# A change to a kernel

A Trainium2 kernel in Tile. Each change is traced through the code before it is run; then its result is given, and at the end why.

## The inputs

From the reference program:

~~~python
D_MODEL = 1024
BATCH = 1
SEQ = 512
DEPTH = 1
HEAD_DIM = 64
RWKV_HEADS = 8
RWKV_WIDTH = RWKV_HEADS * HEAD_DIM
ATT_Q_HEADS = 8
ATT_KV_HEADS = 2
ATT_GROUP = ATT_Q_HEADS // ATT_KV_HEADS
ATT_WIDTH = ATT_Q_HEADS * HEAD_DIM
KV_WIDTH = ATT_KV_HEADS * HEAD_DIM
WINDOW = 128
BLOCK = 128
DECAY_LORA = 32
ICLR_LORA = 32
GATE_LORA = 96
D_FF = 2816
N_BRANCH = 2
RMS_EPS = 1e-6
GN_EPS = 64e-5
RWKV_COLS = 3 * RWKV_WIDTH + DECAY_LORA + ICLR_LORA + GATE_LORA
ATT_COLS = ATT_WIDTH + 2 * KV_WIDTH
GATE_COLS = N_BRANCH * D_MODEL
IN_COLS = RWKV_COLS + ATT_COLS + GATE_COLS
kernel_name = "rwkv7_swa_sink_macaron_hybrid"
_first_inputs = setup_inputs
_narrow_inputs = setup_inputs
~~~

The reference program's inputs, by name, type and shape:

~~~text
x: float32 [1, 512, 1024]
ffn1_norm: float32 [1, 1024]
ffn1_w_gate: float32 [1, 1024, 2816]
ffn1_w_up: float32 [1, 1024, 2816]
ffn1_w_down: float32 [1, 2816, 1024]
mix_norm: float32 [1, 1024]
w_in: float32 [1, 1024, 4512]
rwkv_mu: float32 [1, 1696]
rwkv_w0: float32 [1, 512]
rwkv_w_lora_up: float32 [1, 32, 512]
rwkv_a0: float32 [1, 512]
rwkv_a_lora_up: float32 [1, 32, 512]
rwkv_g_lora_up: float32 [1, 96, 512]
rwkv_k_k: float32 [1, 512]
rwkv_k_a: float32 [1, 512]
rwkv_r_k: float32 [1, 8, 64]
rwkv_ln_w: float32 [1, 512]
rwkv_ln_b: float32 [1, 512]
attn_q_norm: float32 [1, 64]
attn_k_norm: float32 [1, 64]
attn_sinks: float32 [1, 8]
w_branch_rwkv: float32 [1, 512, 1024]
w_branch_attn: float32 [1, 512, 1024]
w_out: float32 [1, 1024, 1024]
ffn2_norm: float32 [1, 1024]
ffn2_w_gate: float32 [1, 1024, 2816]
ffn2_w_up: float32 [1, 1024, 2816]
ffn2_w_down: float32 [1, 2816, 1024]
final_norm: float32 [1, 1024]
~~~

## The kernel

This version passes the check below. Parts that the changes do not touch are left out, as marked.

~~~python
from contextlib import ExitStack, contextmanager
import concourse.bass as bass
import concourse.tile as tile
from concourse import mybir
from concourse._compat import with_exitstack
from concourse.masks import make_identity
F32 = mybir.dt.float32
F32R = mybir.dt.float32r
U8 = mybir.dt.uint8
AF = mybir.ActivationFunctionType
ALU = mybir.AluOpType
AX = mybir.AxisListType
P = 128
T = 512
RW = 512
D = 1024
KT = D // P
DFF = 2816
FT = DFF // P
GROUPS = ((0, 8), (8, 8), (16, 6))
PAIRS = (set(range(2, 22, 2)), set(range(0, 22, 2)))
SUMS = (1, 1, 1, 1)
HT = T // 2
HD = 64
C = 64
NCH = T // C
NB = T // P
DECAY = 0.6065306597126334
RMS_EPS = 1e-6
GN_EPS = 64e-5
NEG = -1.0e30
PITCH = 4 * (16 * C + 16)
TINY = 1.0e-24
COL_R, COL_K, COL_V, COL_L = 0, 512, 1024, 1536
COL_Q, COL_AK, COL_AV, COL_GR, COL_GA = 1696, 2208, 2336, 2464, 3488
WU = 512
WB = {"a": (4, 4, 4), "b": (3, 3, 3)}
JOBS = ("k0 r0 v0 k1 r1 v1 K V q0 k2 r2 v2 q1 k3 r3 v3 q2 q3 "
        + " ".join([f"g{c}" for c in range(16)] + [f"b{c}" for c in range(8)])).split()
RATIO = 0.65
LUMP = 1280.0
XS = (1, 3, 5, 7)
LATE = 6
GEV = 0
AHEAD = 4
LOE = (1,)
WSUM = 1200.0
HOP = 900.0
class InOrder:
    def __init__(self, tc, engine):
        self.tc, self.engine = tc, engine
    def __getattr__(self, name):
        f = getattr(self.engine, name)
        return lambda *a, **k: self.tc.keep_in_program_order(f(*a, **k))
class Counted:
    def __init__(self, pe):
        self.pe, self.clock = pe, 0.0
    def matmul(self, out, lhsT, rhs, **k):
        self.pe.matmul(out, lhsT=lhsT, rhs=rhs, **k)
        self.clock += 4 * max(_free(lhsT) / 2, _free(rhs)) / 2.4
    def transpose(self, out, in_, ident):
        self.pe.transpose(out, in_, ident)
        self.clock += 2 * _free(in_) / 2.4
def interleave(lanes, pe, dense):
    ready = [0.0] * len(lanes)
    live = list(range(len(lanes)))
    credit = 0.0
    while live:
        i = next((i for i in live if ready[i] <= pe.clock), None)
        if i is None:
# ... lines 71 to 73 left out
        before = pe.clock
# ... lines 75 to 79 left out
        ready[i] = pe.clock + wait
        while credit >= LUMP:
            d = next(dense, 0.0)
            credit = credit - d if d else 0.0
def _free(a):
    n = 1
    for d in a.shape[1:]:
        n *= d
    return n
@with_exitstack
def hybrid_layer_kernel(
    ctx: ExitStack,
    tc: tile.TileContext,
    x, ffn1_norm, ffn1_w_gate, ffn1_w_up, ffn1_w_down, mix_norm, w_in,
    rwkv_mu, rwkv_w0, rwkv_w_lora_up, rwkv_a0, rwkv_a_lora_up, rwkv_g_lora_up,
    rwkv_k_k, rwkv_k_a, rwkv_r_k, rwkv_ln_w, rwkv_ln_b,
    attn_q_norm, attn_k_norm, attn_sinks,
    w_branch_rwkv, w_branch_attn, w_out,
    ffn2_norm, ffn2_w_gate, ffn2_w_up, ffn2_w_down, final_norm,
    out,
    dbg=None,
):
    nc = tc.nc
    v, s, g, pe, dma = nc.vector, nc.scalar, nc.gpsimd, nc.tensor, nc.sync
    ALLP = slice(0, P)
    const = ctx.enter_context(tc.tile_pool(name="const", bufs=1))
    big = ctx.enter_context(tc.tile_pool(name="big", bufs=1))
    wpool = ctx.enter_context(tc.tile_pool(name="wpool", bufs=4))
    gp = ctx.enter_context(tc.tile_pool(name="gp", bufs=1))
    dram = ctx.enter_context(tc.tile_pool(name="dram", bufs=1, space=bass.MemoryType.DRAM))
    cur = {}
    ps = ctx.enter_context(tc.tile_pool(name="ps", bufs=4, space=bass.MemoryType.PSUM))
    def debug(name, ap):
        if dbg is not None and name in dbg:
            dma.dma_start(out=dbg[name], in_=ap)
    BUFS = {"g": 10, "w": 10, "t": 4, "hl": 4, "sm": 2, "fs": 2, "pt": 2, "AR": 3, "UV": 2, "GT": 2, "X": 2, "Zq": 2, "GI": 2,
            "bv": 2, "qn": 2, "S": 3, "tb": 2, "gt": 1, "xt": 4, "th": 4, "tl": 4, "rq": 2, "rd": 2, "Z": 2, "YT": 2, "W": 2, "h": 16, "wx": 5, "mg": 16, "o": 2}
    def slot(tag="g", shape=(P, T), dtype=F32, name=None):
        pool = gp if tag in ("g", "t", "hl", "sm", "fs", "gt") else cur["x" if tag in ("xt", "th", "tl") else "p"]
        return pool.tile(list(shape), dtype, tag=tag, name=name or tag, bufs=BUFS.get(tag, 1))
    @contextmanager
    def phase(name, which="p"):
        with tc.tile_pool(name=name, bufs=1) as p_:
            cur[which] = p_
            yield
    def psmm(st="a"):
        return ps.tile([P, T], F32, tag="mm" + st, name="mm", bufs=1)
    def pssm(st="a"):
        return ps.tile([P, T], F32, tag="sm" + st, name="sm", bufs=3)
    def load_raw(src, nk, nc_, st):
        raw = wpool.tile([P, WU], F32, tag="wr" + st, name="wr", bufs=WB[st][0])
        dma.dma_start(out=raw[:, :nk * nc_].rearrange("p (k c) -> p k c", c=nc_), in_=src)
        return raw
    def split_w(raw, nk, nc_, st, e=None):
        n = nk * nc_
        nb = WB[st]
        hi = wpool.tile([P, WU], F32R, tag="wh" + st, name="wh", bufs=nb[1])
        lo = wpool.tile([P, WU], F32R, tag="wl" + st, name="wl", bufs=nb[2])
        s.copy(out=hi[:, :n], in_=raw[:, :n])
        (e or v).tensor_tensor(out=lo[:, :n], in0=raw[:, :n], in1=hi[:, :n].bitcast(F32), op=ALU.subtract)
        return (hi[:, :n].rearrange("p (k c) -> p k c", c=nc_),
                lo[:, :n].rearrange("p (k c) -> p k c", c=nc_))
    def load_cols(w, c0, ncols, k0=0, k1=KT, st="a", raws=None, e=None):
        r = []
        view = None if raws else w.rearrange("(k p) c -> p k c", p=P)
        step = WU // ncols
        for k in range(k0, k1, step):
            n = min(step, k1 - k)
            raw = raws.pop(0) if raws else load_raw(view[:, k:k + n, c0:c0 + ncols], n, ncols, st)
            hi, lo = split_w(raw, n, ncols, st, e)
            r += [(hi[:, i, :], lo[:, i, :]) for i in range(n)]
        return r
    def mm3(acc, lhs, rhs, first=True, last=True):
        n = len(lhs)
        for k in range(n):
            (ah, al), (bh, bl) = lhs[k], rhs[k]
            pe.matmul(acc, lhsT=ah, rhs=bh, start=(first and k == 0), stop=False)
            pe.matmul(acc, lhsT=ah, rhs=bl, start=False, stop=False)
            pe.matmul(acc, lhsT=al, rhs=bh, start=False, stop=(last and k == n - 1))
    def split(src, hi, lo):
        s.copy(out=hi, in_=src)
        v.tensor_tensor(out=lo, in0=src, in1=hi.bitcast(F32), op=ALU.subtract)
    ident = const.tile([P, P], F32, name="ident")
    make_identity(nc, ident)
    ones = const.tile([P, P], F32, name="ones")
# ... lines 165 to 169 left out
    bones = const.tile([P, P], F32R, name="bones")
    g.tensor_copy(out=bones, in_=bones_)
    eps_rms = const.tile([P, 1], F32, name="eps_rms")
# ... lines 173 to 177 left out
    fn1 = slot("fn1", (P, P))
    dma.dma_start(out=fn1[0:KT, :], in_=ffn1_norm[0].rearrange("(n p) -> n p", p=P))
    xtok = []
    first = {}
    def load_x(j):
        t_ = slot("xt", (P, NB, 2 * P))
        dma.dma_start(out=t_, in_=xv[:, :, j * 2 * P:(j + 1) * 2 * P])
        xtok.append(t_)
    def load_first(which, w, u, st):
        view = w.rearrange("(k p) c -> p k c", p=P)
        first.setdefault(which, []).append(load_raw(view[:, 4 * u:4 * u + 4, 0:P], 4, P, st))
    load_x(0)
    load_first("g", ffn1_w_gate[0], 0, "a")
    load_x(1)
    load_first("u", ffn1_w_up[0], 0, "b")
    load_x(2)
    load_x(3)
    load_first("g", ffn1_w_gate[0], 1, "a")
    load_first("u", ffn1_w_up[0], 1, "b")
    vps = pssm()
    pe.transpose(vps[:, 0:KT], fn1[0:KT, :], ident[0:KT, 0:KT])
    fn1c = const.tile([P, KT], F32, name="fn1c")
    v.tensor_copy(out=fn1c, in_=vps[:, 0:KT])
    xT = [slot("g", name="xT") for k in range(KT)]
    x1d = dram.tile([D, T], F32, name="x1d")
    xh = [big.tile([P, T], F32R, name=f"xh{k}") for k in range(KT)]
    xl = [big.tile([P, T], F32R, name=f"xl{k}") for k in range(KT)]
    xhl = list(zip(xh, xl))
    rs = big.tile([P, T], F32, name="rs")
    def gain_split(k, src, gcol):
        a = s.activation(xh[k], src, AF.Copy, scale=gcol)
        return a, v.scalar_tensor_tensor(out=xl[k], in0=src, scalar=gcol, in1=xh[k].bitcast(F32),
                                         op0=ALU.mult, op1=ALU.subtract)
    ssq_acc = {}
    def ssq_add(k, src, e=None):
        sq = slot("t")
        s.activation(sq, src, AF.Square)
        if k == 0:
            ssq_acc["t"] = sq
        else:
            o = slot("t")
            e = e or (v if k in (1, 3, 5, 7) else g)
            e.tensor_tensor(out=o, in0=ssq_acc["t"], in1=sq, op=ALU.add)
            ssq_acc["t"] = o
    def newton(var, y0, o, tag="t", add=None):
        t_ = slot(tag)
        s.activation(t_, y0, AF.Square)
        if add is None:
            v.tensor_tensor(out=t_, in0=var, in1=t_, op=ALU.mult)
        else:
            v.scalar_tensor_tensor(out=t_, in0=var, scalar=add, in1=t_, op0=ALU.add, op1=ALU.mult)
        v.scalar_tensor_tensor(out=o, in0=t_, scalar=-3.0, in1=y0, op0=ALU.add, op1=ALU.mult)
    def rs_finish():
        p_ = pssm()
        pe.matmul(p_, lhsT=ones, rhs=ssq_acc["t"], start=True, stop=True)
        var = slot("t")
        s.activation(var, p_, AF.Identity, scale=1.0 / D, bias=eps_rms)
        y0 = slot("t")
        s.activation(y0, var, AF.Abs_reciprocal_sqrt)
        m_ = slot("t")
        newton(var, y0, m_)
        v.tensor_scalar(out=rs, in0=m_, scalar1=-0.5, scalar2=None, op0=ALU.mult)
    pe, v, s = (InOrder(tc, e) for e in (nc.tensor, nc.vector, nc.scalar))
    pgu = [pssm("a"), pssm("b")]
    wgu = [[], []]
    def first_split(j):
        wgu[j] += load_cols(None, 0, P, 0, 4, st="ab"[j], raws=first["gu"[j]])
    def first_mm(k):
        for j in (0, 1):
            mm3(pgu[j], wgu[j][k:k + 1], xhl[k:k + 1], first=(k == 0), last=(k + 1 == KT))
    def keep(k, p_):
        if k in XS:
            s.copy(out=xT[k], in_=p_)
        else:
            v.tensor_copy(out=xT[k], in_=p_)
    kept = []
    for k in range(KT):
        p_ = (psmm if k % 4 < 2 else pssm)("ab"[k % 2])
        for b in range(NB):
            pe.transpose(p_[:, b * P:(b + 1) * P], xtok[k // 2][:, b, (k % 2) * P:(k % 2 + 1) * P], ident)
        started = gain_split(k, p_, fn1c[:, k:k + 1])
        if k in (0, 3):
            first_split(0)
# ... lines 261 to 263 left out
        else:
            kept.append((k, p_))
        if k > 1:
            first_mm(k - 2)
        if k == KT - 1:
            nextw = [load_cols(ffn1_w_gate[0], P, P), load_cols(ffn1_w_up[0], P, P, st="b")]
    for k, p_ in kept:
        keep(k, p_)
    for k in (KT - 2, KT - 1):
        first_mm(k)
    pe, v, s = nc.tensor, nc.vector, nc.scalar
    later = ExitStack()
    for i_ in started:
        later.enter_context(tc.issue_after(i_.ins))
    for k in range(KT):
        ssq_add(k, xT[k], v)
    rs_finish()
    cen = const.tile([P, HD], F32, name="cen")
# ... lines 282 to 284 left out
    gmask = const.tile([P, 6, C], F32, name="gmask")
    g.memset(gmask, 1.0)
    for h in (0, 1):
        sl = gmask[h * HD:(h + 1) * HD]
        for a_, op_ in ((0, ALU.is_gt), (1, ALU.is_gt), (2, ALU.is_ge), (3, ALU.is_ge)):
            g.affine_select(out=sl[:, a_, :], in_=sl[:, a_, :], compare_op=op_, fill=0.0,
                            base=0, channel_multiplier=-1, pattern=[[1, C]])
    mcur = const.tile([P, P], F32, name="mcur")
# ... lines 293 to 295 left out
    pprev = const.tile([P, P], U8, name="pprev")
# ... lines 297 to 301 left out
    negs = const.tile([P, 1], F32, name="negs")
    g.memset(negs, NEG)
    smask = const.tile([P, NCH, C], F32, name="smask")
    g.memset(smask, 1.0)
    g.memset(smask[:, :, 0:1], 0.0)
    ctiny = const.tile([P, 1], F32, name="ctiny")
    g.memset(ctiny, -TINY)
    ctiny2 = const.tile([P, 1], F32, name="ctiny2")
    g.memset(ctiny2, TINY)
    eps_gn = const.tile([P, 1], F32, name="eps_gn")
# ... lines 312 to 316 left out
    def add_rows(name, ap, n):
        nonlocal pos
        g.dma_start(out=vin[pos:pos + n, 0:ap.shape[-1]], in_=ap)
        rows[name] = pos
        pos += n
    add_rows("mix_norm", mix_norm[0].rearrange("(n p) -> n p", p=P), 8)
    add_rows("ffn2_norm", ffn2_norm[0].rearrange("(n p) -> n p", p=P), 8)
    add_rows("mu", rwkv_mu[0, 0:1664].rearrange("(n p) -> n p", p=P), 13)
    add_rows("mug", rwkv_mu[:, 1600:1696], 1)
    g.dma_start(out=vin[pos:pos + 1, :].rearrange("p (a b c) -> p a b c", a=2, b=2),
                in_=rwkv_mu[:, 1536:1600].rearrange("p (a c) -> p a c", a=2).unsqueeze(2).broadcast_to([1, 2, 2, 32]))
    pos += 1
    for nm, ap in (("w0", rwkv_w0), ("a0", rwkv_a0), ("k_k", rwkv_k_k), ("k_a", rwkv_k_a),
                   ("ln_w", rwkv_ln_w), ("ln_b", rwkv_ln_b)):
        add_rows(nm, ap[0].rearrange("(n p) -> n p", p=P), 4)
    add_rows("r_k", rwkv_r_k[0].rearrange("(n h) d -> n (h d)", h=2), 4)
    for nm, ap in (("qn", attn_q_norm), ("kn", attn_k_norm)):
        g.dma_start(out=vin[pos:pos + 1, 0:HD], in_=ap)
        g.dma_start(out=vin[pos:pos + 1, HD:P], in_=ap)
        rows[nm] = pos
        pos += 1
    NV = pos
    def block_sums(j, x0, x1, g0, g1):
        a_ = slot("xt", (P, 4, HT))
        t_ = slot("xt", (P, 4, HT))
        lo_, hi_ = slice(0, HT), slice(HT, T)
        v.tensor_tensor(out=a_[:, 0, :], in0=x0[:, hi_], in1=x0[:, lo_], op=ALU.subtract)
        v.tensor_tensor(out=a_[:, 1, :], in0=x1[:, hi_], in1=x1[:, lo_], op=ALU.subtract)
        s.activation(a_[:, 2, :], x0[:, hi_], AF.Copy, scale=g0)
        s.activation(t_[:, 0, :], a_[:, 0, :], AF.Copy, scale=g0)
        for i, (b0, b1) in enumerate(((x1[:, hi_], t_[:, 0, :]), (x1[:, hi_], a_[:, 2, :]), (a_[:, 1, :], t_[:, 0, :]))):
            v.scalar_tensor_tensor(out=t_[:, 1 + i, :], in0=b0, scalar=g1, in1=b1, op0=ALU.mult, op1=ALU.subtract)
        h_ = slot("th", (P, 4, HT), F32R)
        l_ = slot("tl", (P, 4, HT), F32R)
        split(t_, h_, l_)
        return h_, l_
    def ffn_pair(ws, f, tb):
        def b_(c):
            if c < 4:
                return [(tb[j][0][:, c, :], tb[j][1][:, c, :]) for j in range(KT // 2)]
            k, t_ = {4: (0, 0), 5: (1, 0), 6: (1, 1)}[c]
            return [tuple(z[2 * j + k][:, t_ * HT:(t_ + 1) * HT] for z in (xh, xl)) for j in range(KT // 2)]
        raw = []
        for st, w in zip("ab", ws):
            w = w.rearrange("(j k p) c -> p j k c", p=P, k=2)
            q = {}
            for m in (0, 1):
                for k in (0, 1):
                    c = slice((f + m) * P, (f + m + 1) * P)
                    if m == 0:
                        q[m, k] = load_raw(w[:, :, k, c], KT // 2, P, st)
                    else:
                        q[m, k] = slot("wx", (P, WU))
                        dma.dma_start(out=q[m, k].rearrange("p (k c) -> p k c", c=P), in_=w[:, :, k, c])
            raw.append(q)
        def tt(e, o, a, b, op=ALU.add):
            e.tensor_tensor(out=o, in0=a, in1=b, op=op)
        def prod(which, c):
            o = pssm("ab"[cnt[0] % 2])
            cnt[0] += 1
            for j in (0, 1):
                mm3(o[:, j * HT:(j + 1) * HT], parts(which(j), j), b_(c))
            return o
        def parts(r, j):
            h_, l_ = split_w(r, KT // 2, P, "ab"[j])
            return [(h_[:, k, :], l_[:, k, :]) for k in range(KT // 2)]
        cnt = [0]
        E = [(v, g)[n] for n in SUMS]
        x0, x1 = (slot("xt", (P, 2, T)) for _ in (0, 1))
        s1 = slot("g", name="s1")
        p_ = prod(lambda j: raw[j][0, 0], 4)
        s.copy(out=s1, in_=p_)
        p_ = prod(lambda j: raw[j][0, 1], 5)
        tt(v, x0[:, 0], s1, p_)
        S = [slot("wx", (P, WU)) for _ in (0, 1)]
        for j in (0, 1):
            tt(E[0], S[j], raw[j][1, 0], raw[j][1, 1])
        p5 = prod(lambda j: S[j], 0)
        for j in (0, 1):
            tt(E[1], S[j], S[j], raw[j][0, 0], ALU.subtract)
        p_ = prod(lambda j: S[j], 1)
        tt(v, s1, s1, p_)
        for j in (0, 1):
            tt(E[2], raw[j][1, 0], raw[j][0, 0], raw[j][1, 0], ALU.subtract)
        p_ = prod(lambda j: raw[j][1, 0], 2)
        tt(v, x1[:, 0], s1, p_)
        tt(v, s1, s1, p5)
        tt(v, x1[:, 1], x1[:, 0], p5)
        p_ = prod(lambda j: raw[j][1, 1], 3)
        tt(v, x1[:, 0], x1[:, 0], p_, ALU.subtract)
        for j in (0, 1):
            tt(E[3], S[j], raw[j][0, 1], S[j], ALU.subtract)
        p_ = prod(lambda j: S[j], 6)
        tt(v, x0[:, 1], s1, p_)
        return x0, x1
    def ffn_h(wg, wu, f0, nf, pairs, tb, ahead=None):
        hh = []
        def act(gate, up):
            sg = slot("t")
            sv = sg if len(gate.shape) == 2 else sg.rearrange("p (a c) -> p a c", a=2)
            v.tensor_tensor(out=sv, in0=gate, in1=rs if len(gate.shape) == 2 else rs.rearrange("p (a c) -> p a c", a=2),
                            op=ALU.mult)
            s.activation(sg, sg, AF.Silu)
            v.tensor_tensor(out=sv, in0=sv, in1=up, op=ALU.mult)
            h_ = slot("h", dtype=F32R)
            l_ = slot("h", dtype=F32R)
            split(sg, h_, l_)
            hh.append((h_, l_))
        for f in range(f0, f0 + nf):
            if f in pairs:
                for x_ in ffn_pair((wg, wu), f, tb):
                    x_ = x_.rearrange("p t (m c) -> p t m c", m=2)
                    act(x_[:, :, 0, :], x_[:, :, 1, :])
                continue
            if f - 1 in pairs:
                continue
            pw = ahead.pop(0) if ahead else None
            if not pw:
                pw = [load_cols(wg, f * P, P), load_cols(wu, f * P, P, st="b")]
            if isinstance(pw[0], list):
                w, pw = pw, [pssm(), pssm("b")]
                for j in (0, 1):
                    mm3(pw[j], w[j], xhl)
            act(*pw)
        return hh
    rsh = slot("rsh")
    v.tensor_scalar(out=rsh, in0=rs, scalar1=0.5, scalar2=None, op0=ALU.mult)
    tb = [block_sums(j, xT[2 * j], xT[2 * j + 1], fn1c[:, 2 * j:2 * j + 1], fn1c[:, 2 * j + 1:2 * j + 2])
          for j in range(KT // 2)]
    for hi_, (f0, nf) in enumerate(GROUPS):
        hh = ffn_h(ffn1_w_gate[0], ffn1_w_up[0], f0, nf, PAIRS[0], tb, [pgu, nextw] if hi_ == 0 else None)
        if hi_ == 0:
            later.close()
            vps = pssm()
            pe.transpose(vps[:, 0:P], vin, ident)
            vec = const.tile([P, NV], F32, name="vec")
            v.tensor_copy(out=vec, in_=vps[:, 0:NV])
            def col(name, i=0):
                return vec[:, rows[name] + i:rows[name] + i + 1]
            mu0 = rows["mu"]
            omu = const.tile([P, 15], F32, name="omu")
            v.tensor_scalar(out=omu, in0=vec[:, mu0:mu0 + 15], scalar1=-1.0, scalar2=1.0, op0=ALU.mult, op1=ALU.add)
            hkk = const.tile([P, 4], F32, name="hkk")
            v.tensor_scalar(out=hkk, in0=vec[:, rows["k_k"]:rows["k_k"] + 4], scalar1=0.5, scalar2=None, op0=ALU.mult)
            omka = const.tile([P, 4], F32, name="omka")
            v.tensor_scalar(out=omka, in0=vec[:, rows["k_a"]:rows["k_a"] + 4], scalar1=-1.0, scalar2=1.0,
                            op0=ALU.mult, op1=ALU.add)
            hlnw = const.tile([P, 4], F32, name="hlnw")
            v.tensor_scalar(out=hlnw, in0=vec[:, rows["ln_w"]:rows["ln_w"] + 4], scalar1=-0.5, scalar2=None, op0=ALU.mult)
            qkg = const.tile([P, 2], F32, name="qkg")
            v.tensor_tensor(out=qkg[:, 0:1], in0=col("qn"), in1=col("kn"), op=ALU.mult)
            v.tensor_scalar(out=qkg[:, 1:2], in0=qkg[:, 0:1], scalar1=-0.5 * HD ** -0.5, scalar2=None, op0=ALU.mult)
            sink = const.tile([P, 8], F32, name="sink")
            g.dma_start(out=sink, in_=attn_sinks.partition_broadcast(P) if len(attn_sinks.shape) == 1
                        else attn_sinks[0].partition_broadcast(P))
        for k in range(KT):
            pd = psmm("ab"[k % 2])
            mm3(pd, load_cols(ffn1_w_down[0], k * P, P, f0, f0 + nf, st="ab"[k % 2]), hh)
            t_ = slot("t")
            v.tensor_tensor(out=t_, in0=pd, in1=rsh, op=ALU.mult)
            v.tensor_tensor(out=xT[k], in0=xT[k], in1=t_, op=ALU.add)
            if hi_ == len(GROUPS) - 1:
                gain_split(k, xT[k], col("mix_norm", k))
                ssq_add(k, xT[k])
                dma.dma_start(out=x1d[k * P:(k + 1) * P, :], in_=xT[k])
                debug(f"x1_{k}", xT[k])
    for p_ in ffn1[::-1]:
        p_.__exit__(None, None, None)
    rs_finish()
    win = w_in[0]
    def evac_shift(p_, mi, o, n=P):
        pt = slot("pt", (P, T + 4))
        g.memset(pt[:, 0:1], 0.0)
        v.tensor_tensor(out=pt[:n, 1:T + 1], in0=p_[:n], in1=rs[:n], op=ALU.mult)
        s.activation(o[:n], pt[:n, 1:T + 1], AF.Copy, scale=omu[:n, mi:mi + 1])
        v.scalar_tensor_tensor(out=o[:n], in0=pt[:n, 0:T], scalar=vec[:n, mu0 + mi:mu0 + mi + 1],
                               in1=o[:n], op0=ALU.mult, op1=ALU.add)
        return o
# ... lines 495 to 511 left out
    lod = dram.tile([3, RW, T], F32, name="lod")
    raw = load_raw(win.rearrange("(k p) c -> p k c", p=P)[:, :, COL_L:COL_L + HD], KT, HD, "a")
    lw = []
    for u in (0, 1):
        hi, lo = (wpool.tile([P, WU], F32R, tag=t_, name=t_, bufs=WB["a"][1]) for t_ in ("wha", "wla"))
        r_, hi, lo = (t_.rearrange("p (k a c) -> p k a c", a=n, c=32) for t_, n in ((raw, 2), (hi, 4), (lo, 4)))
        for a in (0, 1):
            ra = r_[:, 4 * u:4 * u + 4, a, :].unsqueeze(2).broadcast_to([P, 4, 2, 32])
            ha, la_ = (t_[:, :, 2 * a:2 * a + 2, :] for t_ in (hi, lo))
            s.copy(out=ha, in_=ra)
# ... lines 522 to 534 left out
    s.copy(out=la, in_=l0)
    for r_ in (slice(32, 64), slice(96, P)):
        v.tensor_tensor(out=la[r_], in0=l0[r_], in1=la[r_].bitcast(F32), op=ALU.subtract)
    gd = dram.tile([2 * D, T], F32, name="gd")
    COLS = {"k": COL_K, "r": COL_R, "v": COL_V, "q": COL_Q, "K": COL_AK, "V": COL_AV, "g": COL_GR, "b": 0}
    SHIFT = {"k": 4, "r": 0, "v": 8}
    done = {}
    def finish(what, p_):
        c, i = what[0], int(what[1:] or 0)
        if c == "b":
            t_ = slot("g")
            dma.dma_start(out=t_, in_=gd[(KT + i) * P:(KT + i + 1) * P, :])
            s.activation(t_, t_, AF.Sigmoid)
            v.tensor_tensor(out=t_, in0=t_, in1=p_, op=ALU.mult)
            m2s.append(t_)
            return
        if c in SHIFT:
            o = evac_shift(p_, SHIFT[c] + i, slot("g"))
        elif c == "q":
            o = slot("w", name="qn")
            s.copy(out=o, in_=p_)
        elif c == "g" and GEV:
            o = slot("gt")
            s.copy(out=o, in_=p_)
            g.tensor_tensor(out=o, in0=o, in1=rs, op=ALU.mult)
            dma.dma_start(out=gd[i * P:(i + 1) * P, :], in_=o)
        else:
            o = slot("gt" if c == "g" else "w")
            v.tensor_tensor(out=o, in0=p_, in1=rs, op=ALU.mult)
            if c == "g":
# ... lines 565 to 571 left out
    def next_job():
        for n, what in enumerate(jobs):
            c, i = what[0], int(what[1:] or 0)
            if c == "b" and not yas or c in SHIFT and i > begun["p"] + 1 or c == "q" and i > begun["a"] + 1:
                continue
            return jobs.pop(n)
        return None
    def dense_stream():
        ahead = []
        count = 0
        while True:
            while len(ahead) < AHEAD:
                what = next_job()
                if what is None:
                    break
                c, i = what[0], int(what[1:] or 0)
                for u in ((0,) if c == "b" else (0, 1)):
                    ahead.append((what, u, "ab"[count % 2], load_cols(
                        w_branch_attn[0] if c == "b" else win, COLS[c] + i * P, P, 4 * u, 4 * u + 4, st="ab"[count % 2],
                        e=(v, g)[LOE[(2 * count + u) % len(LOE)]])))
                count += 1
            if not ahead:
                if not jobs:
                    return
                yield 0.0
                continue
            what, u, sx, w_ = ahead.pop(0)
            c = what[0]
            if u == 0:
# ... lines 601 to 610 left out
    def load_yas():
        for i in range(4):
            o = slot("t")
            dma.dma_start(out=o, in_=yd_[(4 + i) * P:(5 + i) * P, :])
            h_, l_ = (slot("w", dtype=F32R, name="yas") for _ in (0, 1))
            split(o, h_, l_)
            yas.append((h_, l_))
    jobs = list(JOBS)
    sp = Counted(pe)
    dense = dense_stream()
    def need(*whats):
        while not all(w_ in done for w_ in whats):
            yield 300.0
    for i in range(4):
        cs = slice(i * P, (i + 1) * P)
        for kind in range(3):
# ... lines 627 to 638 left out
            else:
                s.activation(o, pz, AF.Sigmoid, bias=col(("w0", "a0")[kind], i))
            dma.dma_start(out=lod[kind, cs, :], in_=o)
    zero = slot("g")
    g.memset(zero, 0.0)
    gis = [dram.tile([2 * NCH * PITCH], F32, name="gi", bufs=2) for _ in (0, 1)]
    for a in gis:
        a = a[:].rearrange("(p c) -> p c", p=P)
        dma.dma_start(out=a[:, 0:T], in_=zero)
        dma.dma_start(out=a[:, T:], in_=zero[:, 0:a.shape[1] - T])
    def head_sums(x_, sx="a"):
        hi = slot("t", dtype=F32R, name="hi")
        s.copy(out=hi, in_=x_)
        lo = slot("t", dtype=F32R, name="lo")
        v.tensor_tensor(out=lo, in0=x_, in1=hi.bitcast(F32), op=ALU.subtract)
        yield WSUM
        o = pssm(sx)
        pe.matmul(o, lhsT=bones, rhs=hi, start=True, stop=False)
        pe.matmul(o, lhsT=bones, rhs=lo, start=False, stop=True)
        sp.clock += 430.0
        return o
    def lod_load(kind, i):
        o = slot("g")
        dma.dma_start(out=o, in_=lod[kind, i * P:(i + 1) * P, :])
        return o
    yd_ = dram.tile([D, T], F32, name="yd_")
    def prep(i):
        begun["p"] = max(begun["p"], i)
        yield from need(*(c + str(i) for c in "krv"))
        km, rm, vm = (done.pop(c + str(i)) for c in "krv")
        sg = lod_load(0, i)
        av = lod_load(1, i)
        AR = slot("AR", (P, NCH, 2, C))
# ... lines 672 to 685 left out
        s.activation(E3, dc, AF.Exp, scale=DECAY)
        q = slot("hl", (P, NCH), name="qn")
        v.tensor_tensor(out=q[:, 0:NCH - 1], in0=eM[:, 1:NCH], in1=c3(E2)[:, 0:NCH - 1, C - 1], op=ALU.mult)
        yield 500.0
        sq = slot("t")
        s.activation(sq, km, AF.Square, scale=col("k_k", i))
        pss = yield from head_sums(sq)
        yield 500.0
# ... lines 694 to 704 left out
        BK = slot("BK", (P, NCH, 2, C))
        HS = (slice(0, HD), slice(HD, P))
# ... lines 707 to 719 left out
        GT = slot("GT", (P, NCH // 2, 2, 6, C))
# ... lines 721 to 734 left out
        UV = slot("UV", (P, NCH, 2, C))
# ... lines 736 to 741 left out
        bv = slot("bv")
# ... lines 743 to 745 left out
    def blocks(t, b, i, j):
        base = t[:, i * b:(i + 1) * b, j * b:(j + 1) * b]
        ap = [list(q_) for q_ in base.ap]
        return bass.AP(tensor=base.tensor, offset=base.offset, ap=[ap[0], [2 * b * 17, 8 // b], ap[1], ap[2]])
    def bmm(o, a_, b_, pr, n, b, r=None):
        r = r or b
        np_ = o.shape[0]
        pv_ = pr[0:np_, 0:n * r * b * b].rearrange("p (m s c u) -> p m s c u", m=n, s=r, c=b)
        sh = [np_, r, b, b]
        for m in range(n):
            v.tensor_tensor(out=pv_[:, m], in0=a_[:, m].unsqueeze(2).broadcast_to(sh),
                            in1=b_[:, m].rearrange("p u c -> p c u").unsqueeze(1).broadcast_to(sh), op=ALU.mult)
        v.tensor_reduce(out=o, in_=pv_, axis=AX.X, op=ALU.add)
    def solve(i, st):
        GT = st["GT"]
        GI = slot("GI", (P, NCH, C))
        U = slot("U", (HD, 16, 16))
        Y = slot("Y", (HD, 16, 16))
# ... lines 764 to 767 left out
        tm = dram.tile([2 * NCH * PITCH], F32, name="tm", bufs=2)
        yd = dram.tile([HD, 256], F32, name="yd", bufs=2)
        gi = gis[i % 2]
        def mats(a, h):
            return a[h * NCH * PITCH:(h + 1) * NCH * PITCH].rearrange("(n z) -> n z", z=PITCH)[:, 0:C * C].rearrange(
                "n (s c) -> s n c", c=C)
        def diag(a, b, n, off):
            a = a[:].rearrange("(m z) -> m z", z=PITCH * b // C)[0:n]
            ap = [list(q_) for q_ in a.ap]
            return bass.AP(tensor=a.tensor, offset=a.offset + off, ap=[ap[0], [C, 16], [1, 16]])
# ... lines 778 to 786 left out
        for b in (2, 4, 8):
            pr = slot("pr", (P, 512))
            V = slot("V", (HD, 64))[:, 0:8 * b].rearrange("p (m s c) -> p m s c", s=b, c=b)
# ... lines 790 to 801 left out
        W, X = slot("W", (P, 1, 4, 16)), slot("W", (P, 1, 4, 16))
        for o, a_, b_ in ((W, Y0, U1), (X, W, Y1)):
            for r in (0, 2):
                bmm(o[:, 0, r:r + 2], a_[:, :, r:r + 2], b_, pr, 1, 16, 2)
            yield 2000.0
        for r in range(4):
# ... lines 808 to 813 left out
    def wkv(i, sx):
        while st[i] is None or "GI" not in st[i]:
            yield 300.0
        AR, GT, UV, GI, q = (st[i][n_] for n_ in ("AR", "GT", "UV", "GI", "q"))
        HS = (slice(0, HD), slice(HD, P))
        OS = (slice(HD, P), slice(0, HD))
        Y1T = slot("YT", (P, 256))
        Y1Tv = Y1T.rearrange("p (n c) -> p n c", c=32)
        v.transpose(Y1Tv[0:32], GI[0:32, :, 0:32])
# ... lines 823 to 825 left out
        for n in range(NCH):
            for h in (0, 1):
                r0 = h * HD
                sp.matmul(p1[r0 + 32:r0 + HD, n * 32:(n + 1) * 32], lhsT=GT[r0:r0 + 32, n // 2, h, n % 2, 32:],
                          rhs=Y1Tv[r0:r0 + 32, n, :], start=True, stop=True)
        P1 = slot("YT", (P, 256))
        for r0 in (32, 96):
            s.copy(out=P1[r0:r0 + 32], in_=p1[r0:r0 + 32, 0:256])
# ... lines 834 to 847 left out
        for n in range(NCH):
# ... lines 849 to 855 left out
            X = slot("X", (P, C))
# ... lines 857 to 889 left out
            yield HOP
        ended.append(i)
        gl = slot("pt", (P, T + 4), name="gl")[:, 0:T]
        dma.dma_start(out=gl, in_=lod[2, i * P:(i + 1) * P, :])
# ... lines 894 to 904 left out
        v.tensor_tensor(out=ysb, in0=ysb, in1=m_, op=ALU.mult)
        v.tensor_scalar(out=ysb, in0=ysb, scalar1=hlnw[:, i:i + 1], scalar2=col("ln_b", i),
                        op0=ALU.mult, op1=ALU.add)
        v.tensor_tensor(out=ysb, in0=ysb, in1=st[i]["bv"], op=ALU.add)
        v.tensor_tensor(out=ysb, in0=ysb, in1=gl, op=ALU.mult)
        debug(f"yr{i}", ysb)
# ... lines 911 to 913 left out
        yield 0.0
    def qk_norm(x_, gcol, o):
        sq = slot("w", name="tb")
        s.activation(sq, x_, AF.Square)
        yield 1000.0
        pss = yield from head_sums(sq, "b")
        yield 500.0
        var = slot("w", name="tb")
        s.activation(var, pss, AF.Identity, scale=1.0 / HD, bias=eps_rms)
        y0 = slot("w", name="tb")
        s.activation(y0, var, AF.Abs_reciprocal_sqrt)
        newton(var, y0, y0, "w")
        v.scalar_tensor_tensor(out=o, in0=x_, scalar=gcol, in1=y0, op0=ALU.mult, op1=ALU.mult)
    def att_kv():
        yield from need("K", "V")
        kn, vT = done.pop("K"), done.pop("V")
        yield from qk_norm(kn, qkg[:, 1:2], kn)
        ks = slot("w", name="ks")
# ... lines 932 to 937 left out
        s.copy(out=vtok, in_=pvt)
        kvs.append(((kn, ks), vtok.rearrange("p (b c) -> p b c", c=P)))
        yield 5000.0
    def att_q(i):
        begun["a"] = i
        yield from need(f"q{i}")
        qr = done.pop(f"q{i}")
        sq = slot("w", name="tb")
        s.activation(sq, qr, AF.Square)
        yield 1000.0
        pq = pssm("b")[:, 0:2 * NB].rearrange("p (b h) -> p b h", h=2)
        for b in range(NB):
            sp.matmul(pq[:, b, :], lhsT=sq[:, b * P:(b + 1) * P], rhs=bones.bitcast(F32)[:, 0:P:HD], start=True, stop=True)
        rq = slot("rq", (P, 4, NB, 2))
        var, y0, t0, o = (rq[:, j] for j in range(4))
        v.tensor_tensor(out=var, in0=pq, in1=rsc[:, 1, :].unsqueeze(2).broadcast_to([P, NB, 2]), op=ALU.mult)
        v.tensor_scalar(out=var, in0=var, scalar1=RMS_EPS, scalar2=None, op0=ALU.add)
# ... lines 955 to 959 left out
        v.tensor_tensor(out=o, in0=o, in1=rsc[:, 0, :].unsqueeze(2).broadcast_to([P, NB, 2]), op=ALU.mult)
        qs_.append((qr, o))
        yield 1500.0
    def att(i):
        yield from att_q(i)
        (qn, rq), (kd, vtv) = qs_[i], kvs[0]
        kv = i // 2
        po = pssm("b")
        for h in (0, 1):
            hq = 2 * i + h
            hs = slice(h * HD, (h + 1) * HD)
            S = slot("w", name="S")
            Sv = S.rearrange("p (b c) -> p b c", c=P)
            for b2 in (0, 1):
                pS = pssm("b")
                pSv = pS.rearrange("p (b a c) -> p b a c", b=2, a=2)
                for bb in (0, 1):
                    b = 2 * b2 + bb
                    qs = qn[hs, b * P:(b + 1) * P]
                    if b == 0:
                        sp.matmul(pSv[:, 0, 1, :], lhsT=qs, rhs=kd[(kv + h) % 2][hs, 0:P], start=True, stop=True)
# ... lines 981 to 990 left out
            v.tensor_reduce(out=mx, in_=Sv, axis=AX.X, op=ALU.max)
            v.tensor_tensor(out=mx, in0=mx, in1=rq[:, :, h], op=ALU.mult)
            v.tensor_scalar(out=nm, in0=mx, scalar1=sink[:, hq:hq + 1], scalar2=-1.0, op0=ALU.max, op1=ALU.mult)
            yield 1500.0
            for b in range(NB):
                s.activation(Sv[:, b, :], Sv[:, b, :], AF.Exp, scale=rq[:, b, h:h + 1], bias=nm[:, b:b + 1],
                             accum_out=dn[:, b:b + 1])
            s.activation(es, nm, AF.Exp, bias=sink[:, hq:hq + 1])
# ... lines 999 to 1026 left out
    def lane_p(j):
        for i in (j, j + 2):
            while i > 1 and st[i - 1] is None:
                yield 300.0
            yield from prep(i)
            yield from solve(i, st[i])
    def lane_w(j):
        for i in (j, j + 2):
            yield from wkv(i, "ab"[j])
    def lane_a():
        yield from att_kv()
        for i in range(4):
            yield from att(i)
        yield 3000.0
        load_yas()
        yield 3000.0
    interleave([lane_w(0), lane_w(1), lane_p(0), lane_p(1), lane_a()], sp, dense)
    for _ in dense:
        pass
    for i in range(4):
        o = ys.get(i)
        if i < 3:
            o = slot("t")
            dma.dma_start(out=o, in_=yd_[i * P:(i + 1) * P, :])
        split(o, xh[i], xl[i])
    mix1.__exit__(None, None, None)
    ffn2x = phase("ffn2x", "x")
    ffn2x.__enter__()
    tb = []
    with phase("mix2"):
        mg = []
        for k in range(KT):
            m1 = slot("g")
            dma.dma_start(out=m1, in_=gd[k * P:(k + 1) * P, :])
            s.activation(m1, m1, AF.Sigmoid)
            sx = "ab"[k % 2]
            pr_ = psmm(sx)
            mm3(pr_, load_cols(w_branch_rwkv[0], k * P, P, 0, 4, st=sx), xhl[0:4])
            v.tensor_tensor(out=m1, in0=m1, in1=pr_, op=ALU.mult)
            v.tensor_tensor(out=m1, in0=m1, in1=m2s[k], op=ALU.add)
            h_ = slot("mg", dtype=F32R)
            l_ = slot("mg", dtype=F32R)
            split(m1, h_, l_)
            mg.append((h_, l_))
        acc = [[slot("g", name="acc") for _ in (0, 1)] for b in range(NB)]
        for k in range(KT):
            p_ = psmm("ab"[k % 2])
            mm3(p_, load_cols(w_out[0], k * P, P, st="ab"[k % 2]), mg)
            xk = slot("g", name="xk")
            dma.dma_start(out=xk, in_=x1d[k * P:(k + 1) * P, :])
            v.tensor_tensor(out=xk, in0=xk, in1=p_, op=ALU.add)
            debug(f"x2_{k}", xk)
            gain_split(k, xk, col("ffn2_norm", k))
            ssq_add(k, xk)
            if k % 2:
                tb.append(block_sums(k // 2, xe, xk, col("ffn2_norm", k - 1), col("ffn2_norm", k)))
            xe = xk
            pt_ = pssm()
            for b in range(NB):
                pe.transpose(pt_[:, b * P:(b + 1) * P], xk[:, b * P:(b + 1) * P], ident)
            for b in range(NB):
                s.copy(out=acc[b][k // 4][:, (k % 4) * P:(k % 4 + 1) * P], in_=pt_[:, b * P:(b + 1) * P])
    rs_finish()
    prc = pssm()
    for b in range(NB):
        pe.transpose(prc[:, b * P:(b + 1) * P], rs[:, b * P:(b + 1) * P], ident)
    rcol = const.tile([P, NB], F32, name="rcol")
    v.tensor_scalar(out=rcol, in0=prc.rearrange("p (b c) -> p b c", c=P)[:, :, 0], scalar1=0.5, scalar2=None,
                    op0=ALU.mult)
    ffn2 = phase("ffn2")
    ffn2.__enter__()
    fnb = slot("fnb", (P, D))
    s.dma_start(out=fnb, in_=final_norm[0].partition_broadcast(P))
    fs = const.tile([P, NB, 8], F32, name="fs")
    ov = out[0].rearrange("(b p) d -> p b d", p=P)
    for hi_, (f0, nf) in enumerate(GROUPS):
        hh = ffn_h(ffn2_w_gate[0], ffn2_w_up[0], f0, nf, PAIRS[1], tb)
        for dh in (0, 1):
            wd = []
            for f in range(nf):
                wd += load_cols(ffn2_w_down[0], dh * 512, 512, f0 + f, f0 + f + 1, st="ab"[f % 2])
            pds = ([psmm(), psmm("b"), pssm(), pssm("b")] if dh == 0
                   else [pssm(), pssm("b"), pssm(), pssm("b")])
            end = hi_ == len(GROUPS) - 1 and dh == 1
            nt = 6 if end else 0
            def down(f, b):
                bs = slice(b * P, (b + 1) * P)
                mm3(pds[b], [(a[:, bs], c[:, bs]) for a, c in hh[f:f + 1]], wd[f:f + 1],
                    first=(f == 0), last=(f + 1 == nf))
            for f in range(nf - nt):
                for b in range(NB):
                    down(f, b)
            for b in range(NB):
                for f in range(nf - nt, nf):
                    down(f, b)
                a_ = acc[b][dh]
                v.scalar_tensor_tensor(out=a_, in0=pds[b], scalar=rcol[:, b:b + 1], in1=a_, op0=ALU.mult, op1=ALU.add)
                if hi_ == len(GROUPS) - 1 and dh == 0:
                    j_ = slot("t")
                    s.activation(j_, a_, AF.Square, scale=1.0 / 32, accum_out=fs[:, b, 0:1])
                    v.tensor_scalar(out=fs[:, b, 1:2], in0=fs[:, b, 0:1], scalar1=RMS_EPS, scalar2=None, op0=ALU.add)
                    v.tensor_tensor(out=a_, in0=a_, in1=fnb[:, 0:512], op=ALU.mult)
                if end:
                    m0, m1, y0, va, t0, t1, r_ = (fs[:, b, j:j + 1] for j in range(1, 8))
                    j_ = slot("t")
                    s.activation(j_, a_, AF.Square, scale=1.0 / 32, accum_out=m1)
                    s.activation(y0, m1, AF.Abs_reciprocal_sqrt, bias=m0)
                    v.tensor_tensor(out=va, in0=m1, in1=m0, op=ALU.add)
                    v.tensor_scalar(out=t0, in0=y0, scalar1=y0, scalar2=va, op0=ALU.mult, op1=ALU.mult)
                    v.tensor_scalar(out=t1, in0=t0, scalar1=-0.5, scalar2=1.5, op0=ALU.mult, op1=ALU.add)
                    v.tensor_tensor(out=r_, in0=t1, in1=y0, op=ALU.mult)
                    s.activation(acc[b][0], acc[b][0], AF.Copy, scale=r_)
                    s.dma_start(out=ov[:, b, 0:512], in_=acc[b][0])
                    v.scalar_tensor_tensor(out=a_, in0=a_, scalar=r_, in1=fnb[:, 512:1024], op0=ALU.mult, op1=ALU.mult)
                    dma.dma_start(out=ov[:, b, 512:1024], in_=a_)
    ffn2.__exit__(None, None, None)
    ffn2x.__exit__(None, None, None)
_INS = ["x", "ffn1_norm", "ffn1_w_gate", "ffn1_w_up", "ffn1_w_down", "mix_norm", "w_in", "rwkv_mu", "rwkv_w0",
        "rwkv_w_lora_up", "rwkv_a0", "rwkv_a_lora_up", "rwkv_g_lora_up", "rwkv_k_k", "rwkv_k_a", "rwkv_r_k",
        "rwkv_ln_w", "rwkv_ln_b", "attn_q_norm", "attn_k_norm", "attn_sinks", "w_branch_rwkv", "w_branch_attn",
        "w_out", "ffn2_norm", "ffn2_w_gate", "ffn2_w_up", "ffn2_w_down", "final_norm"]
_OUTS = [((1, 512, 1024), "float32")]
def kernel(**inputs):
    import numpy as _np
    import concourse.bacc as _bacc
    import concourse.tile as _tile
    from concourse import mybir as _mybir
    from concourse.bass_utils import run_bass_kernel_spmd as _run
    nc = _bacc.Bacc("TRN2", target_bir_lowering=False, num_devices=1)
    arrays, args = {}, []
    for name in _INS:
        a = _np.ascontiguousarray(inputs[name])
        arrays[f"in_{name}_dram"] = a
        args.append(nc.dram_tensor(f"in_{name}_dram", a.shape, _mybir.dt.from_np(a.dtype), kind="ExternalInput").ap())
    for i, (shape, dtype) in enumerate(_OUTS):
        dt = _mybir.dt.from_np(_np.dtype(dtype))
        args.append(nc.dram_tensor(f"out_{i}_dram", shape, dt, kind="ExternalOutput").ap())
    with _tile.TileContext(nc) as tc:
        hybrid_layer_kernel(tc, *args)
    r = _run(nc, [arrays], core_ids=[0])
    got = tuple(r.results[0][f"out_{i}_dram"] for i in range(len(_OUTS)))
    return got[0]
~~~

## The check

Each version is built for the chip and then run in the instruction-level simulator with its race detector on. The run must end, and the outputs must be finite and agree with the reference within bounds. A version can fail by a data race, a semaphore race, a deadlock, NaN or inf, wrong values, a read of memory that it has not written, or a refusal by the build. The simulator fills memory that was never written with NaN and refuses most reads of bytes that still belong to an earlier tile. Tile gives a tile its slot at its first write; tiles of one tag take their slots in the order in which the code first writes them, while other ready work may be reordered; a deadlock over slots is found when the kernel is built.

## Change 1, to the kernel above

~~~diff
--- before.py
+++ after.py
@@ -21,6 +21,7 @@
 PAIRS = (set(range(2, 22, 2)), set(range(0, 22, 2)))
 SUMS = (1, 1, 1, 1)
 HT = T // 2
+EARLY = 6
 HD = 64
 C = 64
 NCH = T // C
@@ -113,7 +114,7 @@
         if dbg is not None and name in dbg:
             dma.dma_start(out=dbg[name], in_=ap)
     BUFS = {"g": 10, "w": 10, "t": 4, "hl": 4, "sm": 2, "fs": 2, "pt": 2, "AR": 3, "UV": 2, "GT": 2, "X": 2, "Zq": 2, "GI": 2,
-            "bv": 2, "qn": 2, "S": 3, "tb": 2, "gt": 1, "xt": 4, "th": 4, "tl": 4, "rq": 2, "rd": 2, "Z": 2, "YT": 2, "W": 2, "h": 16, "wx": 5, "mg": 16, "o": 2}
+            "bv": 2, "qn": 2, "S": 3, "tb": 2, "gt": 1, "xt": 4, "th": 4, "tl": 4, "rq": 2, "rd": 2, "Z": 2, "YT": 2, "W": 2, "h": 16, "wx": 6, "mg": 16, "o": 2}
     def slot(tag="g", shape=(P, T), dtype=F32, name=None):
         pool = gp if tag in ("g", "t", "hl", "sm", "fs", "gt") else cur["x" if tag in ("xt", "th", "tl") else "p"]
         return pool.tile(list(shape), dtype, tag=tag, name=name or tag, bufs=BUFS.get(tag, 1))
@@ -336,7 +337,7 @@
         rows[nm] = pos
         pos += 1
     NV = pos
-    def block_sums(j, x0, x1, g0, g1):
+    def block_sums(x0, x1, g0, g1):
         a_ = slot("xt", (P, 4, HT))
         t_ = slot("xt", (P, 4, HT))
         lo_, hi_ = slice(0, HT), slice(HT, T)
@@ -350,9 +351,12 @@
         l_ = slot("tl", (P, 4, HT), F32R)
         split(t_, h_, l_)
         return h_, l_
-    def ffn_pair(ws, f, tb):
+    tb, late, s1tag = [], [], ["g"]
+    def ffn_pair(ws, f):
         def b_(c):
             if c < 4:
+                while late:
+                    tb.append(block_sums(*late.pop(0)))
                 return [(tb[j][0][:, c, :], tb[j][1][:, c, :]) for j in range(KT // 2)]
             k, t_ = {4: (0, 0), 5: (1, 0), 6: (1, 1)}[c]
             return [tuple(z[2 * j + k][:, t_ * HT:(t_ + 1) * HT] for z in (xh, xl)) for j in range(KT // 2)]
@@ -382,11 +386,11 @@
             return [(h_[:, k, :], l_[:, k, :]) for k in range(KT // 2)]
         cnt = [0]
         E = [(v, g)[n] for n in SUMS]
-        x0, x1 = (slot("xt", (P, 2, T)) for _ in (0, 1))
-        s1 = slot("g", name="s1")
+        s1 = slot(s1tag[0], name="s1")
         p_ = prod(lambda j: raw[j][0, 0], 4)
         s.copy(out=s1, in_=p_)
         p_ = prod(lambda j: raw[j][0, 1], 5)
+        x0 = slot("xt", (P, 2, T))
         tt(v, x0[:, 0], s1, p_)
         S = [slot("wx", (P, WU)) for _ in (0, 1)]
         for j in (0, 1):
@@ -399,6 +403,7 @@
         for j in (0, 1):
             tt(E[2], raw[j][1, 0], raw[j][0, 0], raw[j][1, 0], ALU.subtract)
         p_ = prod(lambda j: raw[j][1, 0], 2)
+        x1 = slot("xt", (P, 2, T))
         tt(v, x1[:, 0], s1, p_)
         tt(v, s1, s1, p5)
         tt(v, x1[:, 1], x1[:, 0], p5)
@@ -409,7 +414,7 @@
         p_ = prod(lambda j: S[j], 6)
         tt(v, x0[:, 1], s1, p_)
         return x0, x1
-    def ffn_h(wg, wu, f0, nf, pairs, tb, ahead=None):
+    def ffn_h(wg, wu, f0, nf, pairs, ahead=None):
         hh = []
         def act(gate, up):
             sg = slot("t")
@@ -424,7 +429,7 @@
             hh.append((h_, l_))
         for f in range(f0, f0 + nf):
             if f in pairs:
-                for x_ in ffn_pair((wg, wu), f, tb):
+                for x_ in ffn_pair((wg, wu), f):
                     x_ = x_.rearrange("p t (m c) -> p t m c", m=2)
                     act(x_[:, :, 0, :], x_[:, :, 1, :])
                 continue
@@ -439,12 +444,11 @@
                     mm3(pw[j], w[j], xhl)
             act(*pw)
         return hh
-    rsh = slot("rsh")
+    rsh = slot("g", name="rsh")
     v.tensor_scalar(out=rsh, in0=rs, scalar1=0.5, scalar2=None, op0=ALU.mult)
-    tb = [block_sums(j, xT[2 * j], xT[2 * j + 1], fn1c[:, 2 * j:2 * j + 1], fn1c[:, 2 * j + 1:2 * j + 2])
-          for j in range(KT // 2)]
+    late += [(xT[j], xT[j + 1], fn1c[:, j:j + 1], fn1c[:, j + 1:j + 2]) for j in range(0, KT, 2)]
     for hi_, (f0, nf) in enumerate(GROUPS):
-        hh = ffn_h(ffn1_w_gate[0], ffn1_w_up[0], f0, nf, PAIRS[0], tb, [pgu, nextw] if hi_ == 0 else None)
+        hh = ffn_h(ffn1_w_gate[0], ffn1_w_up[0], f0, nf, PAIRS[0], [pgu, nextw] if hi_ == 0 else None)
         if hi_ == 0:
             later.close()
             vps = pssm()
@@ -1052,7 +1056,8 @@
     mix1.__exit__(None, None, None)
     ffn2x = phase("ffn2x", "x")
     ffn2x.__enter__()
-    tb = []
+    tb.clear()
+    s1tag[0] = "s1"
     with phase("mix2"):
         mg = []
         for k in range(KT):
@@ -1079,7 +1084,11 @@
             gain_split(k, xk, col("ffn2_norm", k))
             ssq_add(k, xk)
             if k % 2:
-                tb.append(block_sums(k // 2, xe, xk, col("ffn2_norm", k - 1), col("ffn2_norm", k)))
+                a_ = xe, xk, col("ffn2_norm", k - 1), col("ffn2_norm", k)
+                if k < EARLY:
+                    tb.append(block_sums(*a_))
+                else:
+                    late.append(a_)
             xe = xk
             pt_ = pssm()
             for b in range(NB):
@@ -1095,12 +1104,14 @@
                     op0=ALU.mult)
     ffn2 = phase("ffn2")
     ffn2.__enter__()
-    fnb = slot("fnb", (P, D))
-    s.dma_start(out=fnb, in_=final_norm[0].partition_broadcast(P))
     fs = const.tile([P, NB, 8], F32, name="fs")
     ov = out[0].rearrange("(b p) d -> p b d", p=P)
     for hi_, (f0, nf) in enumerate(GROUPS):
-        hh = ffn_h(ffn2_w_gate[0], ffn2_w_up[0], f0, nf, PAIRS[1], tb)
+        hh = ffn_h(ffn2_w_gate[0], ffn2_w_up[0], f0, nf, PAIRS[1])
+        if hi_ == len(GROUPS) - 1:
+            fnb = [slot("wx", name="fnb") for _ in (0, 1)]
+            for j in (0, 1):
+                s.dma_start(out=fnb[j], in_=final_norm[0, j * 512:(j + 1) * 512].partition_broadcast(P))
         for dh in (0, 1):
             wd = []
             for f in range(nf):
@@ -1125,7 +1136,7 @@
                     j_ = slot("t")
                     s.activation(j_, a_, AF.Square, scale=1.0 / 32, accum_out=fs[:, b, 0:1])
                     v.tensor_scalar(out=fs[:, b, 1:2], in0=fs[:, b, 0:1], scalar1=RMS_EPS, scalar2=None, op0=ALU.add)
-                    v.tensor_tensor(out=a_, in0=a_, in1=fnb[:, 0:512], op=ALU.mult)
+                    v.tensor_tensor(out=a_, in0=a_, in1=fnb[0], op=ALU.mult)
                 if end:
                     m0, m1, y0, va, t0, t1, r_ = (fs[:, b, j:j + 1] for j in range(1, 8))
                     j_ = slot("t")
@@ -1137,7 +1148,7 @@
                     v.tensor_tensor(out=r_, in0=t1, in1=y0, op=ALU.mult)
                     s.activation(acc[b][0], acc[b][0], AF.Copy, scale=r_)
                     s.dma_start(out=ov[:, b, 0:512], in_=acc[b][0])
-                    v.scalar_tensor_tensor(out=a_, in0=a_, scalar=r_, in1=fnb[:, 512:1024], op0=ALU.mult, op1=ALU.mult)
+                    v.scalar_tensor_tensor(out=a_, in0=a_, scalar=r_, in1=fnb[1], op0=ALU.mult, op1=ALU.mult)
                     dma.dma_start(out=ov[:, b, 512:1024], in_=a_)
     ffn2.__exit__(None, None, None)
     ffn2x.__exit__(None, None, None)
~~~

### Trace

1. The diff in order.
 - `EARLY = 6` is a new module constant.
 - `"wx"` goes from 5 to 6 buffers.
 - `block_sums` loses its `j` parameter.
 - `tb, late, s1tag = [], [], ["g"]` become shared lists. `ffn_pair` and `ffn_h` lose `tb`, and `b_(c)` drains `late` when c < 4.
 - In `ffn_pair`, `s1` takes its tag from `s1tag[0]`, and the `x0` and `x1` calls move to just before their first writes.
 - `rsh` moves from its own tag to `g`, and the ffn1 block sums go into `late`.
 - Before mix2, `tb.clear()` runs and `s1tag[0] = "s1"`. In mix2, k = 1, 3, 5 are summed at once and k = 7 is deferred.
 - `fnb` changes from one [P, 1024] tile to two [P, 512] tiles of tag `wx`, loaded in the last group. Two readers are renamed.

2. Names and scope. `tb`, `late` and `s1tag` are bound before `ffn_pair` runs. The kernel body touches `late` with `+=` and `append` only, in the scope that bound it, so `b_` sees one list. The printed later rebinding of `tb` is gone. `block_sums(*late.pop(0))` passes (x0, x1, g0, g1), which matches the new signature, and its body never used `j`.

3. ffn1, are the deferred operands right? `range(0, KT, 2)` gives j = 0, 2, 4, 6: (xT[0], xT[1], gain columns 0 and 1) up to (xT[6], xT[7], columns 6 and 7). These are the old `2*j` and `2*j+1` pairs in the same order. `pop(0)` with `append` keeps tb[0..3] in order, and `while late` drains all four before `tb[j]` is indexed.

4. Does xT change before the late read? GROUPS[0] covers f = 0..7. f = 0 and 1 come from `ahead` (pgu, nextw) and use `xhl`, never tb. f = 2 is the first pair. Its products run c = 4, 5, then 0, and the sums are traced at c = 0. The update `out=xT[k], in0=xT[k]` comes only after `ffn_h` returns, so the sums read the original x, and the tracked read-then-write dependency holds the update back. `later.close()` also still follows the drain.

5. Tag `xt`, 4 slots, ffn1. The four `xtok` tiles end with their transposes. At f = 2, `tt(v, x0[:, 0], s1, p_)` writes x0 first, so x0 holds one slot through all four block sums, since `tt(v, x0[:, 1], ...)` comes last. Is there a cycle? Each block sum needs a_ and t_.
 - Sum 0 takes two of the three free slots.
 - Sum 1 puts a_ in the third, and its t_ needs a_ or t_ of sum 0.
 - Both of those have ended by the end of `split(t_, h_, l_)`, which waits on no matmul.
 Sums 2 and 3 repeat this. A strict ring would return to x0 and lock, so the allocation rule matters. The passing code keeps eight xT tiles in `g` (10 slots) while one `s1` per pair passes through for ten pairs. A strict ring could not do that, so slots come from whatever is free. x1 is first written after product c = 2, when every a_ and t_ can be released without it.

6. Do the later pairs hold? At f = 4, x0 and x1 take two slots while the previous x0 and x1 drain through `act`. Four suffice, and `late` is empty. `th` and `tl` get exactly four tiles each.

7. Tag `g`, 10 slots, ffn1. There are 8 xT, 1 rsh and 1 s1: ten. s1 of the next pair waits for `tt(v, x0[:, 1], s1, p_)` of the previous one, which needs nothing from the next pair. `ssq_add`, `act` and the down products use `t`, not `g`. `vin` is created in lines left out (312 to 316) and lives to the end of group 0. Its tag is not visible and no guess is made. The neighbouring `fn1` has its own tag. rsh is released after the last `in1=rsh`, so the mixing code gets its slots back.

8. Tag `wx`. A pair holds four raw tiles (m = 1, k = 0 and 1, two streams) plus S[0] and S[1]. S[1] is first written while all four raw tiles have later readers (`raw[j][1, 0]` at c = 2, `raw[j][1, 1]` at c = 3). The count is therefore six, against the old constant five. Why five passed is not traced here. Six meets the count in full, so the change moves toward safety whichever way the old value worked.

9. Products and PSUM. In `mm3(o[...], parts(which(j), j), b_(c))` the weight split is traced before the drain. The sums use only ACT and Vector work on `xt`, `th` and `tl`. They take no PSUM, `wh` or `wl`, so holding a split weight across them closes no cycle. The first PSUM write order is unchanged. p5 keeps one of three `sma` banks while c = 2 and c = 6 pass through.

10. mix2, `g` slots. acc holds 8, and xk6 with xk7 makes ten. k = 1, 3 and 5 satisfy `k < EARLY`, so tb gets three entries and xk0..xk5 are released as before. xk7 needs xk5's slot, which the early sum at k = 5 frees. From there to the first ffn2 pair, does anything want `g`? `pt_`, `prc`, rcol and fs do not, and s1 now uses tag `s1`, one buffer in the ffn2 pool. With `g` it would have been an eleventh tile and a cycle; `s1tag[0] = "s1"` closes that.

11. The deferred fourth sum. PAIRS[1] contains 0, so the first pair drains `late` at c = 0, with c = 4 and 5 needing only xh and xl. xe is still xk6 when the tuple is built, because `xe = xk` comes after it. The tiles live in `gp`, so leaving phase mix2 does not free them. xt lives in ffn2x, open throughout, and x0 leaves three slots for two tiles. `tb.clear()` removed the ffn1 entries, so tb[3] is the new one.

12. fnb. It is bound when `hi_ == 2`, after `ffn_h` and before the dh loop. Its readers are at hi_ = 2 with dh = 0 (`fnb[0]`, columns 0..511) and `end` (`fnb[1]`, columns 512..1023). `slot("wx")` defaults to [P, 512] F32, matching each half. Its two slots come free once pair f = 20 finishes with its wx tiles, and no wx tile follows. The DMA source `final_norm[0, j * 512:(j + 1) * 512]` is 512 contiguous values broadcast, and the ACT queue is a legal issuer. A repeated source is allowed by the Trainium skill, DMA: Bandwidth & Descriptors; the destination names each element once.

13. Space per partition. ffn1: rsh gives back 2048 bytes and wx adds 2048, so zero. ffn2: fnb gives back 4096, wx adds 2048 and s1 adds 2048, so zero. No other pool grows.

14. Engines. The moved ops keep their engines and operands, all in SBUF starting at partition 0, so no Vector op gains two inputs in different quadrants. The arithmetic is identical, so values should not move.

15. Weighing. The riskiest access is the in-pair block sum taking `xt` slots while x0 is live; by the end of each sum's `split(t_, h_, l_)` its pair is released without any matmul. Next is the full `g` tag, ten of ten in both FFNs, closed by the `s1` tag in ffn2 and in ffn1 open only on the hidden tag of vin. No fault follows from the printed lines, so the forecast is that it passes, with a slot deadlock as the remaining doubt.

Verdict before the run: it passes the check (chance of passing: 88 in 100).

### Result

The version passed the check.

## Why change 1 passed

A near version deadlocked:

~~~text
DeadlockException: Deadlock detected!
Tile wr_9898 (needed by I-9899, InstDMACopy from kernel.py::132) is waiting for a slot of tag 'wra' of pool 'wpool' (bufs=4); all of that tag's slots are held by wr_9330, wr_9332, wr_9614, wr_9616.
Tile wh_9281 (needed by I-9283, InstTensorCopy from kernel.py::139) is waiting for a slot of tag 'wha' of pool 'wpool' (bufs=4); all of that tag's slots are held by wh_9125, wh_9173, wh_9209, wh_9245.
Tile s1_9051 (needed by I-9085, InstTensorCopy from kernel.py::392) is waiting for a slot of tag 'g' of pool 'gp' (bufs=10); all of that tag's slots are held by acc_8522, acc_8523, acc_8524, acc_8525, acc_8526, acc_8527, acc_8528, acc_8529, xk_8934, xk_8989.
[cut]
~~~

From that version to this one (the hunks that bear on the fault; 6 others are left out):

~~~diff
--- before.py
+++ after.py
@@ -352,5 +352,5 @@
         split(t_, h_, l_)
         return h_, l_
-    tb, late = [], []
+    tb, late, s1tag = [], [], ["g"]
     def ffn_pair(ws, f):
         def b_(c):
@@ -387,9 +387,9 @@
         cnt = [0]
         E = [(v, g)[n] for n in SUMS]
-        x0, x1 = (slot("xt", (P, 2, T)) for _ in (0, 1))
-        s1 = slot("g", name="s1")
+        s1 = slot(s1tag[0], name="s1")
         p_ = prod(lambda j: raw[j][0, 0], 4)
         s.copy(out=s1, in_=p_)
         p_ = prod(lambda j: raw[j][0, 1], 5)
+        x0 = slot("xt", (P, 2, T))
         tt(v, x0[:, 0], s1, p_)
         S = [slot("wx", (P, WU)) for _ in (0, 1)]
@@ -1057,4 +1058,5 @@
     ffn2x.__enter__()
     tb.clear()
+    s1tag[0] = "s1"
     with phase("mix2"):
         mg = []
~~~

The tightest place is tag `g` on entering ffn2. The eight `acc` tiles and xk6 and xk7 fill its 10 slots, because `late` keeps the last two for the deferred block sum. The sum drains only at c = 0, and its `a_` and `t_` are of tag `xt`. Tiles of one tag are first written in code order, and `tt(v, x0[:, 0], s1, p_)`, the first write of an `xt` tile in the pair, comes before the sum. So the sum waits for x0, and x0 waits for s1.

The near version took s1 from `g`. Its message shows s1_9051 waiting, with all ten slots held by eight acc tiles, xk_8934 and xk_8989. Those two are released by the sum, which closes the cycle. That the sum waits through the `xt` order is likely, since the printed part of the message does not name that link. The `wr` and `wh` waits listed with it are likely work stuck behind the pair.

Here `s1tag[0] = "s1"`, with `s1 = slot(s1tag[0], name="s1")`, gives s1 its own slot in ffn2, so x0 is written, the sum runs, and xk6 and xk7 go free. In ffn1 s1 stays in `g`, where eight xT, rsh and s1 make ten. The kernel before the change had no such cycle: it summed k = 7 inside mix2. The deciding rules are the stated slot rules, together with the code.

On a chip. No chip run of this version is shown, and a pass in the simulator leaves that open.

The trace in hindsight. The forecast was right. Step 10 decided it: acc 8 plus xk6 and xk7 is ten, and s1 in `g` would be the eleventh. It asserts the cycle without its link through `xt`, though step 5 had noted that x0 is written first. Step 9 is false in "while c = 2 and c = 6 pass through": the last read of p5, `tt(v, x1[:, 1], x1[:, 0], p5)`, comes before c = 3 and c = 6 in the code, so only c = 1 and c = 2 are traced while it is needed. Step 7 is false in "s1 of the next pair waits for `tt(v, x0[:, 0], s1, p_)` of the previous one": s1 is rewritten and read after that line, and its last read is `tt(v, x0[:, 1], s1, p_)` at the end of the pair. That line needs nothing from the next pair, so the step's conclusion stands. Step 8 counts six `wx` tiles correctly but leaves open why five passed. Step 7 rested on a left-out line for vin; the pass settles that no deadlock over slots arises there. The space sums of step 13 recount to zero.

To carry over. When a computation is deferred past a phase, count the slots its inputs keep in their tag, and check that nothing written before it, in any tag that it also uses, waits for a slot of that tag.
